# A change to a kernel

A Trainium2 kernel in raw Bass. Each change is traced through the code before it is run; then its result is given, and at the end why.

## The inputs

From the reference program:

~~~python
D_MODEL = 1024
BATCH = 1
SEQ = 256
DEPTH = 2
CHUNK = 64
EPS = 1e-6
GM_WIDTH = 1024
GM_GROUPS = 4
GM_BLOCK = 128
MLA_HEADS = 8
MLA_NOPE = 128
MLA_ROPE = 64
MLA_VDIM = 128
MLA_QK_DIM = MLA_NOPE + MLA_ROPE
MLA_Q_RANK = 384
MLA_KV_RANK = 256
MLA_WIDTH = MLA_HEADS * MLA_VDIM
ROPE_THETA = 10000.0
Q_BLOCK = 128
LRU_WIDTH = 1280
LRU_BLOCKS = 16
LRU_BW = LRU_WIDTH // LRU_BLOCKS
LRU_C = 8.0
CONV_W = 4
IN_SIZES = (GM_WIDTH, GM_WIDTH, GM_WIDTH, MLA_Q_RANK, MLA_KV_RANK, MLA_ROPE, MLA_WIDTH,
            LRU_WIDTH, LRU_WIDTH, D_MODEL, D_MODEL, D_MODEL)
N_IN = sum(IN_SIZES)
N_A = DEPTH // 2
N_B = DEPTH - N_A
POOL_WINDOWS = (2, 4, 8, 16)
POOL_GROUP = D_MODEL // len(POOL_WINDOWS)
N_HEADS = 16
HEAD_DIM = 64
N_KV_GROUPS = 4
HEADS_PER_GROUP = N_HEADS // N_KV_GROUPS
CMP_STRIDE = 16
CMP_LEN = 2 * CMP_STRIDE
CMP_HIDDEN = 128
SLC_BLOCK = 64
N_SELECT = 16
WINDOW = 512
Q_BLOCK_2 = 64
N_BRANCH = 3
ROPE_THETA_2 = 500000.0
ROT_DIM = HEAD_DIM // 4
D_FF = 2816
def setup_inputs(seed=0):
    out = dict(first_inputs(seed))
    for name, value in second_inputs(seed + 1).items():
        if name != "x":
            out[name + "_2"] = value
    return out
def setup_inputs(seed=0):
    import zlib
    import numpy as np
    out = dict(_drawn_inputs(seed))
    spreads = {}
    factors = {'gm_ln_g': 4.464,
     'gm_ln_b': 4.127,
     'gm_bs': 3.979,
     'mla_q_norm_g': 8.0,
     'mla_kv_norm_g': 8.0,
     'lru_b_a': 42.332,
     'lru_b_x': 24.612,
     'norm_kv_2': 8.0,
     'cmp_pos_k_2': 8.0,
     'cmp_pos_v_2': 4.129,
     'ffn_conv_b_2': 4.882,
     'norm_ple_2': 8.0}
    for name, (base, spread) in spreads.items():
        noise = np.random.default_rng([zlib.crc32(name.encode()), seed]).standard_normal(out[name].shape)
        drawn = base * np.exp(spread * noise) if base else spread * noise
        out[name] = __import__('jax').numpy.asarray(drawn.astype(out[name].dtype))
    for name, factor in factors.items():
        out[name] = (out[name] * factor).astype(out[name].dtype)
    return out
~~~

## The kernel

This version passes the check below. Parts that the changes do not touch are left out, as marked.

~~~python
import math
from collections import defaultdict
from contextlib import ExitStack
import numpy as np
import concourse.bass as bass
from concourse import mybir
F32 = mybir.dt.float32
F32R = mybir.dt.float32r
I32 = mybir.dt.int32
ACT = mybir.ActivationFunctionType
ALU = mybir.AluOpType
AX = mybir.AxisListType
P = 128
D = 1024
TOK = 256
TT = TOK // P
KT = D // P
# ... lines 18 to 24 left out
LT = LRU // P
# ... lines 26 to 38 left out
SW = 256
PIECE = 1024
RING = 6
SHIFT = 16
# ... lines 43 to 48 left out
ROW2 = {}
_at = 2 * P
for _name, _n in (("mix", L * KT), ("kv", KT), ("ffn", L * KT), ("ple", L * KT), ("posk", 16), ("posv", 16)):
    ROW2[_name] = _at
# ... lines 53 to 80 left out
SLOTS = STEPS = weight_slots()
PROJ_C = [(0, 2), (2, 4), (6, 4)]
DOWN = [(0, 2)] + [(2 + 4 * n, 4) for n in range(5)]
# ... lines 84 to 88 left out
def halves(k):
    return (0, (k + 1) // 2), ((k + 1) // 2, k)
# ... lines 91 to 144 left out
ROW = {}
# ... lines 146 to 164 left out
    def value(self, key, more=0):
        return self.n[key] + more
    def given(self, key, k=1):
        self.n[key] += k
        return k
    def taken(self, key, k=1):
        self.n[key] += k
        return self.n[key]
    def bank(self, ring, j=0):
        return (self.n[ring] + j) % 4 + (0 if ring == "J" else 4)
    def turn(self, ring, j=0):
        return (self.n[ring] + j) // 4 + 1
    def go(self, key, k):
        self.n[key] += k
def program(nc, slots, ins, out):
    ctx = ExitStack()
    with ctx:
# ... lines 182 to 191 left out
        def kb(n):
# ... lines 193 to 203 left out
        h_hi = sb("h_hi", [P, KT, TOK], F32R)
        h_lo = sb("h_lo", [P, KT, TOK], F32R)
        m = sb("m", [P, KT, TOK])
        w_hi = [sb(f"w_hi{b}", [P, PIECE + SHIFT], F32R) for b in range(RING)]
        landing = overlay([(f"raw{b}", [P, PIECE + SHIFT], F32) for b in range(RING)])
        raw = [landing[f"raw{b}"] for b in range(RING)]
        w_lo = [sb(f"w_lo{b}", [P, PIECE + SHIFT], F32R) for b in range(RING)]
        hf = sb("hf", [P, 2, TOK])
        o = overlay(
# ... lines 213 to 237 left out
            [kb(17), ("ident_r", [P, P], F32R), ("causal_r", [P, P], F32R), ("rtmp", [P, 2, TOK], F32),
             ("om", [P, 2, TT, 256], F32), ("otmp", [P, 2, 256], F32), ("Tc", [P, TT, NH, 16], F32)],
            [kb(28), ("q2", [P, KT, TOK], F32), ("kr2", [P, 4, TOK], F32), ("kz", [P, 2, 4, 2, TOK], F32),
             ("h2_hi", [P, KT, TOK], F32R), ("h2_lo", [P, KT, TOK], F32R), ("gtT", [P, TOK], F32), ("tcT", [P, NG, TOK], F32),
             kb(1), ("w1", [P, 2, 16, P], F32), ("cc", [P, 2 * NG + 1, TOK], F32), ("w2", [P, 2, P], F32), ("ge", [P, 4, 60], F32),
             ("ang", [P, 4, TOK], F32), ("vcz", [P, NG, 256], F32)],
            [kb(56), ("t1T", [P, 4, 4, P], F32), ("t0T", [P, 4, 2, P], F32)],
            [kb(78), ("T1", [P, 2, 4, 2, TOK], F32), ("T0", [P, 2, 4, 2, P], F32)],
            [kb(103), (None, [P, 496], F32), ("TcP", [P, TT, NH, 32], F32)],
        )
        ps = [ctx.enter_context(nc.psum_tensor(f"bank{b}", [P, 512], F32)) for b in range(8)]
        sems = {n: ctx.enter_context(nc.semaphore(n)) for n in (
            [f"raw_full{b}" for b in range(RING)] + ["hi_done", "w_split", "w_begun"]
            + [f"full{b}" for b in range(8)] + [f"free{b}" for b in range(8)]
            + ["const_in", "const_first", "x_in0", "x_in1", "post_in", "final_in", "rows_zero", "rows_in", "rows_first", "rows_pool", "par_ready", "x_part", "sq_part",
               "sq_bias", "root", "inverse", "xs_ready",
               "h_hi_done", "h_ready", "act_part", "dve_step", "act_step", "conv_ready", "cq_raw", "cq_f", "c_hi_done",
               "c_ready", "ms_c", "rstd_c", "kr_raw", "kr_ready", "qr_raw", "q_ready", "kv_ready", "gate_zero",
               "gate_in", "gate_used", "attn_dead", "s_ready", "p_exp", "p_ready", "pT_ready", "zb_ready", "y_f",
               "y_hi_done", "y_ready", "yc_f", "yc_hi_done", "yc_ready", "ln_sq", "ln_rstd", "m_hi_done", "v_ready", "ln_in", "ws_in", "wsT_ready", "vn_ready", "u_dead", "ln_part",
               "tanh_ready", "gates_ready", "sqrt_ask", "sqrt_done", "m_f", "m_ready", "gate_ready", "decay_part",
# ... lines 259 to 265 stand in the diff
        q, qr, kn, vm, kr, krz, xc, zc = o["q"], o["qr"], o["kn"], o["vm"], o["kr"], o["krz"], o["xc"], o["zc"]
        S1, S0, p0T, p1T, zb, yb_hi, yb_lo = (o[k] for k in ("S1", "S0", "p0T", "p1T", "zb", "yb_hi", "yb_lo"))
        vT, lng, lnb, uz, yc_hi, yc_lo = (o[k] for k in ("vT", "lng", "lnb", "uz", "yc_hi", "yc_lo"))
        rec = o["rec"]
# ... lines 270 to 277 left out
        y2_hi, y2_lo, ua, ug, sg = (o[k] for k in ("y2_hi", "y2_lo", "ua", "ug", "sg"))
# ... lines 279 to 288 left out
        def piece_of(slot, half):
            piece = 2 * slot + half
            k0, k1 = halves(SLOTS[slot][0])[half]
            return piece, piece % RING, (k1 - k0) * SLOTS[slot][1]
        def weights(t, slot, b, size=PIECE):
            first = place(slot) if b % 2 == 0 else SHIFT - place(slot)
            return t[b][:, first:first + size]
# ... lines 296 to 298 left out
        def _(sp):
            w = Walk(sp, "sp")
            def load(j, src):
# ... lines 302 to 304 left out
                for half, (k0, k1) in enumerate(halves(k)):
                    piece, b, size = piece_of(slot, half)
                    if piece >= RING:
                        sp.wait_ge(sems["w_begun"], piece - RING + 2)
                    sp.dma_start(weights(raw, slot, b, size).rearrange("p (k n) -> p k n", n=n), src[:, k0:k1, :])\
                        .then_inc(sems[f"raw_full{b}"], 16)
            def load_query(j, src):
                for half, (c0, c1) in enumerate(((0, NOPE), (NOPE, QKD))):
                    piece, b, size = piece_of(w.n["S"] + j, half)
                    sp.wait_ge(sems["w_begun"], piece - RING + 2)
# ... lines 315 to 325 left out
            for l in range(L):
# ... lines 327 to 349 left out
                def wide_square(label, t, c0):
                    for n in range(2):
                        for k in range(2):
                            load(k, rows_of(t, l, k * 4 * P, 4, c0 + n * 512, 512))
                        w.go("S", 2)
# ... lines 355 to 404 left out
            for t in range(TT):
                for half in range(2):
                    cols = slice(half * 512, (half + 1) * 512)
                    sp.wait_ge(sems["out_ready"], 2 * t + half + 1)
                    sp.dma_start(out[0, t * P:(t + 1) * P, cols], m_t[:, t, cols]).then_inc(sems["stored"], 16)
            sp.wait_ge(sems["stored"], 2 * 16 * TT)
        def layer_rows(l, name):
# ... lines 412 to 414 left out
            src = ins[key][l]
# ... lines 416 to 418 left out
        def credit(pool):
            pool.sem_inc(sems["b_used"], 1)
            pool.sem_inc(sems["f_ready"], 2)
            for b in range(8):
                pool.sem_inc(sems[f"free{b}"], 1)
        @block.gpsimd
        def _(pool):
# ... lines 426 to 438 left out
            def row(first, n, src):
                pool.dma_start(rows[first % P:first % P + n, first // P, :], src).then_inc(sems["rows_in"], 16)
# ... lines 441 to 455 left out
            for l in range(L):
# ... lines 457 to 461 left out
                for g, t in enumerate((ins["lru_w_a"], ins["lru_w_x"])):
                    for pair, r, rb, nr, cc, cb, ncol, b in gate_pieces():
                        src = t[bass.ds(l, 1), b:b + 9:8, rb:rb + nr, cb:cb + ncol].rearrange("a h i j -> i (a h) j")
                        pool.dma_start(wg[r:r + nr, g, :, pair, cc:cc + ncol], src).then_inc(sems["gate_in"], 16)
# ... lines 466 to 480 left out
            pool.dma_start(pool_a[:, :, :], ins["shape_constants"][:, NCONST:NCONST + 4 * 3 * P]
                           .rearrange("p (g n) -> p g n", g=4)).then_inc(sems["pool_in"], 16)
            pool.dma_start(scale_b[:, :], ins["pool_scale_2"].rearrange("l n -> (l n)").partition_broadcast(P))\
                .then_inc(sems["pool_in"], 16)
# ... lines 485 to 495 left out
            pool.memset(vcz[:, :, :], 0.0).then_inc(sems["nsa_zero"], w.given("nsa_zero"))
            pool.wait_ge(sems["nsa_zero"], w.value("nsa_zero"))
# ... lines 498 to 503 left out
        def _(pe):
            w = Walk(pe, "pe")
            def half_ready(slot, half):
                piece, b, _ = piece_of(slot, half)
                pe.wait_ge(sems["w_split"], piece + 1)
                return b
            def begun(mm):
                mm.then_inc(sems["w_begun"], w.given("w_begun"))
            def three(out_, lh, ll, rh, rl, start, stop, begins=False):
                first = pe.matmul(out_, lh, rh, start=start, stop=False)
                if begins:
                    begun(first)
                pe.matmul(out_, lh, rl, start=False, stop=False)
                return pe.matmul(out_, ll, rh, start=False, stop=stop)
            def plain(c0, width=P):
                return lambda t, k, n: t[:, k * n + c0:k * n + c0 + width]
            def features(j, job, cols, act, k0=0, start=True, stop=True, ready=None, tiles=KT,
# ... lines 521 to 524 left out
                banks = [w.bank("J", job + t) for t in range(len(cols))]
                if start:
                    for t, bank in enumerate(banks):
                        pe.wait_ge(free[bank], w.turn("J", job + t))
                parts = [(half, k, ka) for half, (ka, kb) in enumerate(halves(k_tiles)) if half in only
                         for k in range(ka, kb)]
                for half, k, ka in parts:
                    if k == ka:
                        b = half_ready(slot, half)
                    if ready:
                        pe.wait_ge(sems[ready], w.value(ready, k0 + k + 1 - tiles))
                    for t, col in enumerate(cols):
# ... lines 537 to 540 left out
                        if k == parts[-1][1] and stop:
                            mm.then_inc(sems[f"full{banks[t]}"], 1)
            def queries(j, job):
                slot = w.n["S"] + j
                for half, n in ((0, 2), (1, 1)):
                    banks = [w.bank("J", job + 2 * half + t) for t in range(n)]
                    for t, bank in enumerate(banks):
                        pe.wait_ge(free[bank], w.turn("J", job + 2 * half + t))
                    b = half_ready(slot, half)
                    for k in range(3):
                        for t, bank in enumerate(banks):
                            at = (k * n + t) * P
                            mm = three(acc(bank), weights(w_hi, slot, b)[:, at:at + P], weights(w_lo, slot, b)[:, at:at + P],
# ... lines 554 to 556 left out
            def tokens(j, job, act, k0=0, start=True, stop=True, ready=None, tiles=KT, only=(0, 1)):
                slot = w.n["S"] + j
                k_tiles, n = SLOTS[slot]
                banks = [w.bank("J", job + t) for t in range(TT)]
                if start and 0 in only:
                    for t, bank in enumerate(banks):
                        pe.wait_ge(free[bank], w.turn("J", job + t))
                for half in only:
                    ka, kb = halves(k_tiles)[half]
                    b = half_ready(slot, half)
                    for k in range(ka, kb):
                        if ready:
                            pe.wait_ge(sems[ready], w.value(ready, k0 + k + 1 - tiles))
                        for t in range(TT):
                            hi, lo = (a[:, k0 + k, t * P:(t + 1) * P] for a in act)
                            cols = slice((k - ka) * n, (k - ka + 1) * n)
                            mm = three(ps[banks[t]][:, 0:n], hi, lo, weights(w_hi, slot, b)[:, cols], weights(w_lo, slot, b)[:, cols],
# ... lines 574 to 585 stand in the diff
                            b = half_ready(slot, half)
                            first_piece = (j, half) == (parts[0][0], 0)
                            for k in range(ka, kb):
                                hi, lo = (a[:, k0 + k, t * P:(t + 1) * P] for a in act)
                                cols = slice((k - ka) * n, (k - ka + 1) * n)
                                mm = three(ps[bank][:, 0:n], hi, lo, weights(w_hi, slot, b)[:, cols], weights(w_lo, slot, b)[:, cols],
                                           k0 + k == 0, (j, k) == (parts[-1][0], k_tiles - 1),
                                           k == ka and first_piece == (t == 0))
                    mm.then_inc(sems[f"full{bank}"], 1)
            def wide_square(label, act, ready=None, in_turn=False):
                for n in range(2):
                    if n and in_turn:
                        tokens_in_turn([(0, 0), (1, 4)], 2, act)
                    else:
                        for k in range(2):
                            tokens(k, 2 * n, act, k0=4 * k, start=k == 0, stop=k == 1, ready=None if n else ready)
                    w.go("S", 2)
                w.go("J", 4)
            def side(j=0):
                b = w.bank("K", j)
                pe.wait_ge(free[b], w.turn("K", j))
                return b
            def filled(ins, b):
                ins.then_inc(sems[f"full{b}"], 1)
                w.go("K", 1)
            def turn_token(t, src):
                for k in range(KT):
                    b = w.bank("K", k % 4)
                    if t == 0 and k < 4:
                        pe.wait_ge(free[b], w.turn("K", k % 4))
                    if src is not x and k % 4 == 0:
                        pe.wait_ge(sems["xs_ready"], w.taken("xs_ready"))
                    at = (k // 4) * TOK + t * P
                    mm = pe.transpose(ps[b][:, at:at + P], src[:, t, k * P:(k + 1) * P], c["ident"])
                    if t == TT - 1 and k >= 4:
                        mm.then_inc(sems[f"full{b}"], 1)
# ... lines 622 to 629 stand in the diff
                b = side()
                for n, src in enumerate(blocks):
                    mm = pe.transpose(ps[b][:, n * P:(n + 1) * P], src, c["ident"])
                filled(mm, b)
            def keys_values(j, job, act):
                slot = w.n["S"] + j
                bs_ = [half_ready(slot, half) for half in range(2)]
                hi, lo = ([weights(t, slot, b).rearrange("p (h n) -> p h n", h=4) for b in bs_] for t in (w_hi, w_lo))
                for t in range(4):
                    bank = w.bank("J", job + t)
                    pe.wait_ge(free[bank], w.turn("J", job + t))
                    for k in range(2):
                        mm = three(acc(bank), hi[k][:, t, 0:NOPE], lo[k][:, t, 0:NOPE],
                                   act[0][:, k, :], act[1][:, k, :], k == 0, k == 1)
                    mm.then_inc(sems[f"full{bank}"], 1)
                for t in range(TT):
                    bank = w.bank("J", job + 4 + t)
                    pe.wait_ge(free[bank], w.turn("J", job + 4 + t))
                    for k in range(2):
                        mm = three(ps[bank][:, :], act[0][:, k, t * P:(t + 1) * P], act[1][:, k, t * P:(t + 1) * P],
                                   hi[k][:, :, NOPE:2 * P], lo[k][:, :, NOPE:2 * P], k == 0, k == 1, t == TT - 1)
                    mm.then_inc(sems[f"full{bank}"], 1)
# ... lines 652 to 662 stand in the diff
                    w.go("S", 2), w.go("J", 4)
                    if l == i == 0:
                        pe.wait_ge(sems["rows_in"], 16 * (ROW_LOADS - len(LAYER_ROWS)))
                        for u in range(3):
# ... lines 667 to 672 left out
                for job, t0, n in ((6, 0, 3), (7, 3, 2)):
                    b = w.bank("J", job)
                    pe.wait_ge(free[b], w.turn("J", job))
# ... lines 676 to 681 left out
                for t in range(LT):
                    rep, o_ = t // 5, t % 5
                    near = [(n, i_) for n, (oo, i_) in enumerate(PAIRS) if oo == o_]
                    for g in range(2):
                        b = side()
# ... lines 687 to 791 left out
                for n in range(2):
                    for j, (k, tiles) in enumerate(PROJ_C):
                        if n == 1 and j == 2:
                            turn_merged(0)
                        tokens(j, 2 * n, (yc_hi, yc_lo), k0=k, start=j == 0, stop=j == 2,
                               ready=None if n else "yc_ready", tiles=LT)
# ... lines 798 to 812 left out
            def ple_product(l):
                pe.wait_ge(sems["p_ready2"], l + 1)
                bs_ = [half_ready(w.n["S"], half) for half in range(2)]
                for u, (n, t) in enumerate(QUARTERS):
                    bank = w.bank("J", u)
                    pe.wait_ge(free[bank], w.turn("J", u))
                    for k in range(2):
                        hi, lo = (a[:, 2 * l + k, t * P:(t + 1) * P] for a in (p_hi, p_lo))
                        cols = slice(n * 512, (n + 1) * 512)
# ... lines 822 to 830 left out
            def pooled(g):
# ... lines 832 to 834 left out
                for t in range(TT):
                    for k in range(2):
                        pe.wait_ge(sems["h_ready"], w.value("h_ready", 2 * g + k + 1 - KT))
                        slot = w.n["S"]
                        cols = slice((2 * (g % 2) + k) * SW, (2 * (g % 2) + k + 1) * SW)
                        tok = slice(t * P, (t + 1) * P)
                        mm = three(ps[bank][:, t * SW:(t + 1) * SW], h_hi[:, 2 * g + k, tok], h_lo[:, 2 * g + k, tok],
                                   weights(w_hi, slot, b)[:, cols], weights(w_lo, slot, b)[:, cols], k == 0, k == 1, g % 2 == 0 and t == 0 and k == 0)
# ... lines 843 to 846 left out
            pe.wait_ge(sems["pool_in"], 32)
            for u, (n, t) in enumerate(TOKEN_MAJOR):
# ... lines 849 to 852 left out
                for f in range(2):
                    g = 2 * n + f
                    o_ = ps[bank][:, f * SW:(f + 1) * SW]
                    for k in range(t + 1):
                        mm = pe.matmul(o_, pool_a[:, g, (t + k) * P:(t + k + 1) * P], pt[:, k, g * SW:(g + 1) * SW],
# ... lines 858 to 863 stand in the diff
                turn_x()
                for i in range(FT // 2):
                    features(0, 0, TWO, h, ready="h_ready")
                    features(1, 2, TWO, h)
                    w.go("S", 2), w.go("J", 4)
                w.go("f_ready", FT)
                for n in range(2):
                    for j, (k, tiles) in enumerate(DOWN[:4] if n else DOWN):
# ... lines 872 to 885 stand in the diff
                assert w.n["K"] == k0 + NSA_AT[name], name
                return side()
            def score_job(name):
                if name not in LATE_SCORES:
                    return job(name)
# ... lines 891 to 897 left out
            def emptied(name):
                if name in LATE_SCORES:
                    b = w.bank("J", LATE_SCORES[name])
                    pe.wait_ge(free[b], w.turn("J", LATE_SCORES[name]) + 1)
                    return
# ... lines 903 to 909 stand in the diff
            pe.wait_ge(sems["pos_set"], 2)
            pe.wait_ge(sems["cc_ready"], w.taken("cc_ready"))
            b = job("hidden")
            for n in range(2):
# ... lines 914 to 916 left out
            filled(mm, b)
            for u in range(2):
                b = job(f"keys{u}")
# ... lines 920 to 922 left out
                filled(mm, b)
            for j in (4, 5):
                tokens(j, 2 * j, h)
            w.go("S", 6), w.go("J", 12)
            h2 = (h2_hi, h2_lo)
            pe.wait_ge(sems["h2_ready"], KT)
# ... lines 929 to 932 left out
            b = job("kc")
# ... lines 934 to 990 left out
            def combine2(g):
                b = score_job(f"C{g}")
                pe.wait_ge(sems["o_ready"], 2 * g + 2)
# ... lines 994 to 1000 left out
            def project2(groups, order, turn=None):
                for g in groups:
                    pe.wait_ge(sems["o_split"], g + 1)
                    for half in range(2):
# ... lines 1005 to 1007 left out
                        for at, (n, t) in enumerate(order):
# ... lines 1009 to 1013 left out
                            cols = slice(n * 512, (n + 1) * 512)
# ... lines 1015 to 1031 left out
            pe.wait_ge(sems["masks_r"], 1)
# ... lines 1033 to 1052 left out
            pe.wait_ge(sems["tc_done"], 1)
# ... lines 1054 to 1077 left out
        def _(act):
            w = Walk(act, "act")
            def hi(j, half, ahead=2):
                slot = w.n["S"] + j + ahead
                if slot < len(SLOTS):
                    piece, b, size = piece_of(slot, half)
                    act.wait_ge(sems[f"raw_full{b}"], landed(piece))
                    act.copy(weights(w_hi, slot, b, size), weights(raw, slot, b, size)).then_inc(sems["hi_done"], 1)
# ... lines 1086 to 1112 left out
            def root(t):
                act.wait_ge(sems["sq_part"], w.value("sq_part"))
                act.wait_ge(sems["sq_bias"], w.taken("sq_bias"))
                act.activation(st[:, 6 + t:7 + t], st[:, 2 * t + 1:2 * t + 2], ACT.Sqrt, bias=st[:, 4 + t:5 + t],
                               scale=1.0 / D).then_inc(sems["root"], w.given("root"))
            def split_h(gain, keep=None):
                for k in range(KT):
                    b = w.bank("K", k % 4)
                    if k < 4:
                        act.wait_ge(full[b], w.turn("K", k))
                    else:
                        act.wait_ge(sems["h_ready"], w.value("h_ready", k - 3))
                    act.activation(h_hi[:, k, :], ps[b][:, (k // 4) * TOK:(k // 4 + 1) * TOK], ACT.Identity, scale=gain(k))\
                        .then_inc(sems["h_hi_done"], w.given("h_hi_done"))
                w.go("h_ready", KT)
                if keep:
                    keep()
                    act.wait_ge(sems["h_ready"], w.value("h_ready"))
                    for k in range(4):
                        act.activation(m[:, k:k + 5:4, :], ps[w.bank("K", k)][:, :].rearrange("p (a n) -> p a n", a=2),
                                       ACT.Identity).then_inc(free[w.bank("K", k)], 1)
# ... lines 1134 to 1139 stand in the diff
            act.wait_ge(sems["const_first"], 16)
            preload(ACT.Sqrt)
            for t in range(TT):
                act.wait_ge(sems[f"x_in{t}"], 16)
                for n in range(2):
                    square_x(n, t)
            hi(0, 0, ahead=0), hi(0, 1, ahead=0)
            w.go("K", 1)
            split_h(lambda k: vec(0, "pre", k))
            hi(1, 0, ahead=0), hi(1, 1, ahead=0)
# ... lines 1150 to 1159 left out
            for l in range(L):
                if l:
                    split_h(lambda k: vec(l, "pre", k))
                    hi(-1, 0), hi(-1, 1)
                for i in range(5):
# ... lines 1165 to 1169 left out
                    for n in range(2):
                        hi(0, n)
                        first_of("J", n, xc[:, dyn(i, 2, n), :], ACT.Identity,
                                 bias=par[:, bass.ds(l * P + (i * 2 + (ROW["cb"] + n)), 1)],
                                 scale=par[:, bass.ds(l * P + (i * 2 + (ROW["cw"] + 3 * LT + n)), 1)])
# ... lines 1175 to 1178 left out
                job = 0
                for j, nt in enumerate((2, 1, 2)):
                    for n in range(2):
                        hi(j, n)
                    for n in range(nt):
                        b = w.bank("J", job)
                        act.wait_ge(full[b], w.turn("J", job))
                        act.activation(m[:, job, :], acc(b), ACT.Square).then_inc(sems["cq_raw"], w.given("cq_raw"))
# ... lines 1187 to 1194 left out
                for t in range(LT):
# ... lines 1196 to 1211 left out
                    act.activation(R[:, t, :], R[:, t, :], ACT.Tanh,
                                          scale=decay[:, bass.ds(l, 1), t])\
# ... lines 1214 to 1370 left out
            def col(r, n=1):
                return par[:, bass.ds(r, n)]
# ... lines 1373 to 1385 left out
            def ffn(l):
# ... lines 1387 to 1392 left out
                for i in range(FT // 2):
                    for s, (dst, c0) in enumerate(((ua, 0), (ug, FT))):
                        for n in range(2):
# ... lines 1396 to 1398 left out
                            first_of("J", 2 * s + n, dst[:, n, :], ACT.Identity,
                                     bias=col(i * 2 + (conv_row(l, 3) + c0 + n)),
                                     scale=col(i * 2 + (conv_row(l, 2) + c0 + n)))
# ... lines 1402 to 1405 left out
                    for n in range(2):
                        act.wait_ge(sems["f_f"], w.taken("f_f"))
                        act.copy(y2_hi[:, dyn(i, 2, n), :], ua[:, n:n + 1, :])\
                            .then_inc(sems["f_hi_done"], w.given("f_hi_done"))
                    w.go("S", 2), w.go("J", 4)
                for n in range(2):
                    for j in range(5 if n else 6):
                        hi(j, 0), hi(j, 1)
                    if n == 0:
                        preload(ACT.Sqrt)
                    for t in range(1 if n else TT):
# ... lines 1417 to 1424 stand in the diff
                    hi(0, 0), hi(0, 1)
                    if n:
                        for t in range(TT):
                            square_part(0, t)
                    else:
                        hi(1, 0), hi(1, 1)
                    for t in range(TT):
                        if n == 0:
                            act.wait_ge(sems["inverse"], w.value("root", t - 1))
                        evac("J", 2 * n + t, G_t[:, t, n * 512:(n + 1) * 512], ACT.Sigmoid, width=512,
                             scale=st[:, 10 + t:11 + t])
# ... lines 1436 to 1445 left out
            k0 = w.n["K"]
            def at(name):
                return NSA_AT[name] - (w.n["K"] - k0)
# ... lines 1449 to 1452 left out
            act.copy(causal_r[:, :], c["causal1"][:, P:TOK]).then_inc(sems["masks_r"], 1)
# ... lines 1454 to 1457 left out
            for j in range(6):
# ... lines 1459 to 1463 left out
                for n in range(2):
# ... lines 1465 to 1467 left out
                    if j < 2:
                        for g_ in range(2):
                            src = ps[b][64 * g_:64 * g_ + 64, 0:TOK]
# ... lines 1471 to 1493 left out
            act.wait_ge(sems["nsa_zero"], 1)
# ... lines 1495 to 1505 left out
            def exps2(g):
                r = g % 2
                for i in range(6):
                    b = w.bank(*score_ring(f"S{g}.{i}"))
                    act.wait_ge(sems["t_max"], w.taken("t_max"))
                    for a in range(2 if i < 4 else 4):
                        if i < 4:
                            dst, src, e = T1[:, r, i, a, :], ps[b][:, a * TOK:(a + 1) * TOK], 8 + 2 * i + a
                        else:
                            dst, src, e = T0[:, r, 2 * (i - 4) + a // 2, a % 2, :], ps[b][:, a * P:(a + 1) * P], 4 * (i - 4) + a
# ... lines 1516 to 1536 left out
            act.wait_ge(sems["tc_ready"], 1)
            act.activation(Tc[:, :, :, :], Tc[:, :, :, :], ACT.Exp).then_inc(sems["tc_exp"], 1)
# ... lines 1539 to 1561 left out
        def _(dve):
            w = Walk(dve, "dve")
            def lo(j, half, ahead=2):
                slot = w.n["S"] + j + ahead
                if slot < len(SLOTS):
                    piece, b, size = piece_of(slot, half)
                    dve.wait_ge(sems["hi_done"], piece + 1)
                    dve.tensor_tensor(weights(w_lo, slot, b, size), weights(raw, slot, b, size), weights(w_hi, slot, b, size).bitcast(F32),
                                      ALU.subtract).then_inc(sems["w_split"], 1)
# ... lines 1571 to 1578 left out
            def scaled_x(t):
                inverse(t)
                for half in range(2):
                    cols = slice(half * 512, (half + 1) * 512)
                    dve.tensor_scalar(G_t[:, t, cols], x[:, t, cols], st[:, 8 + t:9 + t], None, ALU.mult)\
# ... lines 1584 to 1588 left out
            def low_h(gain, keep=False, between=None):
                for k in range(KT):
                    b = w.bank("K", k % 4)
                    if between and k == 4:
                        between()
                    dve.wait_ge(sems["h_hi_done"], w.taken("h_hi_done"))
                    dve.scalar_tensor_tensor(h_lo[:, k, :], ps[b][:, (k // 4) * TOK:(k // 4 + 1) * TOK], gain(k),
                                             h_hi[:, k, :].bitcast(F32), ALU.mult, ALU.subtract)\
                        .then_inc(sems["h_ready"], w.given("h_ready"))
                if not keep:
                    dve.wait_ge(sems["h_ready"], w.value("h_ready"))
# ... lines 1600 to 1605 stand in the diff
                dve.tensor_tensor(x[:, t, n * 512:(n + 1) * 512], x[:, t, n * 512:(n + 1) * 512], ps[b][:, :], ALU.add)\
                    .then_inc(free[b], 1)
            def dyn(i, k, n):
                return bass.ds(i * k + n, 1)
# ... lines 1610 to 1618 left out
            lo(0, 0, ahead=0)
            low_h(lambda k: vec(0, "pre", k), between=lambda: lo(0, 1, ahead=0))
            lo(1, 0, ahead=0), lo(1, 1, ahead=0)
# ... lines 1622 to 1674 left out
            for l in range(L):
# ... lines 1676 to 1802 left out
                def low_y(t, lo_part, hi_part):
                    dve.wait_ge(sems["y_hi_done"], w.taken("y_hi_done"))
                    dve.tensor_tensor(lo_part[:, t, :], hf[:, t % 2, :], hi_part[:, t, :].bitcast(F32),
                                             ALU.subtract).then_inc(sems["y_ready"], w.given("y_ready"))
# ... lines 1807 to 1910 left out
                def set_merged(n, t):
                    b = w.bank("J", t)
                    cols = slice(n * 512, (n + 1) * 512)
                    dve.wait_ge(full[b], w.turn("J", t))
                    dve.tensor_tensor(m_t[:, t, cols], G_t[:, t, cols], ps[b][:, :], ALU.mult).then_inc(free[b], 1)
                def add_merged(n, t, j=None):
                    j = t if j is None else j
                    b = w.bank("J", j)
                    cols = slice(n * 512, (n + 1) * 512)
                    both = hf[:, :, :].rearrange("p a n -> p (a n)")
                    dve.wait_ge(full[b], w.turn("J", j))
                    dve.tensor_tensor(both, G_t[:, t, cols], ps[b][:, :], ALU.mult).then_inc(free[b], 1)
                    dve.wait_ge(free[b], w.turn("J", j) + 1)
                    return dve.tensor_tensor(m_t[:, t, cols], m_t[:, t, cols], both, ALU.add)
                def low_merged(n):
                    for u in range(2):
# ... lines 1927 to 1933 left out
                        dve.sem_inc(sems["m_ready"], w.given("m_ready", 2))
# ... lines 1935 to 1977 left out
                def add_y(n, t):
                    b = w.bank("J", 2 * n + t)
                    dve.wait_ge(free[b], w.turn("J", 2 * n + t) + 1)
                    cols = slice(n * 512, (n + 1) * 512)
# ... lines 1982 to 2004 left out
            def col(r, n=1):
                return par[:, bass.ds(r, n)]
# ... lines 2007 to 2013 left out
            dve.wait_ge(sems["pool_in"], 32)
# ... lines 2015 to 2034 left out
            def ffn(l, finish):
# ... lines 2036 to 2041 left out
                for i in range(FT // 2):
                    for s, (u_, c0) in enumerate(((ua, 0), (ug, FT))):
                        for n in range(2):
                            lo(s, n)
                        for n in range(2):
                            dve.wait_ge(sems["act_part"], w.taken("act_part"))
                            b = w.bank("J", 2 * s + n)
                            for d in (1, 2):
                                ins_ = dve.scalar_tensor_tensor(u_[:, n, d:TOK], ps[b][:, 0:TOK - d],
                                                                col(i * 2 + (conv_row(l, 2 - d) + c0 + n)),
# ... lines 2052 to 2060 left out
                    for n in range(2):
                        dve.wait_ge(sems["f_hi_done"], w.taken("f_hi_done"))
                        t = dyn(i, 2, n)
                        dve.tensor_tensor(y2_lo[:, t, :], ua[:, n:n + 1, :], y2_hi[:, t, :].bitcast(F32),
                                                 ALU.subtract).then_inc(sems["f_ready"], w.given("f_ready"))
                    w.go("S", 2), w.go("J", 4)
                for n in range(2):
                    for j in range(5 if n else 6):
                        lo(j, 0), lo(j, 1)
                    if n:
                        biases()
# ... lines 2072 to 2082 stand in the diff
                    if n:
                        biases()
                    else:
                        lo(1, 0), lo(1, 1)
                        if l == 0:
                            position_terms()
                    for t in range(TT):
                        cols = slice(n * 512, (n + 1) * 512)
                        dve.wait_ge(free[w.bank("J", 2 * n + t)], w.turn("J", 2 * n + t) + 1)
                        dve.tensor_tensor(m_t[:, t, cols], G_t[:, t, cols], m_t[:, t, cols], ALU.mult)\
                            .then_inc(sems["dve_step"], w.given("dve_step"))
                        dve.wait_ge(sems["dve_step"], w.value("dve_step"))
                        dve.tensor_tensor(x[:, t, cols], x[:, t, cols], m_t[:, t, cols], ALU.add)\
# ... lines 2096 to 2101 left out
            def position_terms():
                dve.memset(cc[:, NG, :], 0.0).then_inc(sems["dve_step"], w.given("dve_step"))
                dve.wait_ge(sems["dve_step"], w.value("dve_step"))
                for n, key in enumerate(("posk", "posv")):
                    dve.tensor_copy(cc[:, NG, 32 * n:32 * n + 32:2], col(ROW2[key], 16)).then_inc(sems["pos_set"], 1)
# ... lines 2107 to 2131 left out
            rest, parts = 2 * math.pi, []
# ... lines 2133 to 2136 left out
            src = 0
            for part in parts:
# ... lines 2139 to 2141 left out
                src = 1
# ... lines 2143 to 2160 left out
            def low_h2(tiles):
                for t in tiles:
                    dve.wait_ge(sems["h_hi_done"], w.taken("h_hi_done"))
                    dve.scalar_tensor_tensor(h2_lo[:, t, :], m[:, t, :], col(ROW2["mix"] + KT + t),
                                             h2_hi[:, t, :].bitcast(F32), ALU.mult, ALU.subtract)\
                        .then_inc(sems["h2_ready"], w.given("h2_ready"))
# ... lines 2167 to 2233 left out
            def maxima(g, which=range(6)):
                r = g % 2
                for i in which:
# ... lines 2237 to 2239 left out
                    if i < 4:
                        dst, src = nm[:, r, 8 + 2 * i:10 + 2 * i], ps[b][:, :].rearrange("p (a k) -> p a k", a=2)
                    else:
                        dst, src = nm[:, r, 4 * (i - 4):4 * (i - 4) + 4], ps[b][:, :].rearrange("p (a k) -> p a k", a=4)
                    dve.tensor_reduce(dst, src, AX.X, ALU.max, negate=True).then_inc(sems["t_max"], w.given("t_max"))
# ... lines 2245 to 2259 left out
                    dve.tensor_copy(dst, ps[b][:, :]).then_inc(free[w.bank("K", at(f"X{g}.{n}"))], 1)
            def weigh2(g):
                r = g % 2
                for qt in (1, 0):
                    b = w.bank("K", at(f"V{g}.{qt}"))
                    dve.wait_ge(full[b], w.turn("K", at(f"V{g}.{qt}")))
                    dve.wait_ge(sems["o_ready"], w.value("o_ready"))
# ... lines 2267 to 2271 left out
                    dve.tensor_tensor(om[:, r, qt, :], otmp[:, 0, :], otmp[:, 1, :], ALU.add)\
                        .then_inc(sems["o_ready"], w.given("o_ready"))
            def low_o(g):
# ... lines 2275 to 2282 left out
                dve.sem_inc(sems["o_split"], 1)
# ... lines 2284 to 2305 left out
            dve.tensor_tensor(tc32, tc32, cm[:, :].unsqueeze(2).to_broadcast([P, 32, 16]), ALU.subtract)\
                .then_inc(sems["tc_ready"], 1)
            w.go("S", 4), w.go("J", 8)
            maxima(2, range(2))
            dve.wait_ge(sems["tc_exp"], 1)
# ... lines 2311 to 2316 left out
            dve.tensor_tensor(TcP[:, :, :, 0:16].rearrange("p t h k -> p (t h) k"), tc32,
                              cm[:, :].unsqueeze(2).to_broadcast([P, 32, 16]), ALU.mult).then_inc(sems["tc_done"], 1)
# ... lines 2319 to 2345 left out
            def final(t):
                dve.wait_ge(sems["final_in"], 16)
                inverse(t)
                for half in range(2):
                    cols = slice(half * 512, (half + 1) * 512)
# ... lines 2351 to 2354 left out
def kernel(**inputs):
# ... lines 2356 to 2361 left out
    for name in INPUTS:
        a = _np.ascontiguousarray(inputs[name])
        arrays[f"in_{name}"] = a
        ins[name] = nc.dram_tensor(f"in_{name}", a.shape, _mybir.dt.from_np(a.dtype), kind="ExternalInput").ap()
    a = shape_constants()
    arrays["in_shape_constants"] = a
    ins["shape_constants"] = nc.dram_tensor("in_shape_constants", a.shape, _mybir.dt.float32, kind="ExternalInput").ap()
# ... lines 2369 to 2372 left out
~~~

## The check

Each version is built for the chip and then run in the instruction-level simulator with its race detector on. The run must end, and the outputs must be finite and agree with the reference within bounds. A version can fail by a data race, a semaphore race, a deadlock, NaN or inf, wrong values, a read of memory that it has not written, or a refusal by the build. The simulator fills memory that was never written with NaN and refuses most reads of bytes that still belong to an earlier tile.

## Change 1, to the kernel above

~~~diff
--- before.py
+++ after.py
@@ -259,7 +259,7 @@
                "out_ready", "stored", "b_used"] + ["p_in_done", "pf_ready", "p_hi_done", "p_ready2", "nsa_in", "pos_ready", "sin_ready", "f_f", "f_hi_done", "f_ready",
                "sg_ready", "u_f", "u_hi_done", "u_ready", "hn_ready", "cc_ready", "hid_ready", "gelu_ask", "gelu_done",
                "ge_ready", "kc_ready", "vc_ready", "k2_ready", "q2_ready", "t_ready", "t_exp", "t_done", "o_hi_done",
-               "o_split", "final_ready", "nsa_zero", "masks_r", "h2_ready", "t_max", "tc_ready", "tc_exp", "tc_done", "o_ready", "pool_in", "pos_set"])}
+               "o_split", "final_ready", "nsa_zero", "masks_r", "h2_ready", "t_max", "tc_ready", "tc_exp", "tc_done", "o_ready", "pool_in", "pos_set", "ht_hi", "ht_ready"])}
         full, free = ([sems[f"{k}{b}"] for b in range(8)] for k in ("full", "free"))
         c = {k: cst[:, a:b] for k, (a, b) in CONST.items()}
         R, I, cqv, c_hi, c_lo, wg = o["R"], o["I"], o["cqv"], o["c_hi"], o["c_lo"], o["wg"]
@@ -574,12 +574,14 @@
                                        start and k == 0, stop and k == k_tiles - 1, k == ka and t == 0)
                             if stop and k == k_tiles - 1:
                                 mm.then_inc(sems[f"full{banks[t]}"], 1)
-            def tokens_in_turn(parts, job, act):
+            def tokens_in_turn(parts, job, act, between=None):
                 for t in range(TT):
                     bank = w.bank("J", job + t)
                     if parts[0][1] == 0:
                         pe.wait_ge(free[bank], w.turn("J", job + t))
                     for j, k0 in parts:
+                        if between and (t, j) == (1, parts[1][0]):
+                            between()
                         slot = w.n["S"] + j
                         k_tiles, n = SLOTS[slot]
                         for half, (ka, kb) in enumerate(halves(k_tiles)):
@@ -622,8 +624,16 @@
             def turned_all():
                 w.go("K", KT // 2)
                 w.go("h_ready", KT)
-            def turn_x():
+            def busy(b, n):
+                for _ in range(n):
+                    pe.transpose(ps[b][:, 0:P], c["ident"], c["ident"])
+            def turn_x(ahead=0, between=0):
                 for t in range(TT):
+                    n = between if t else ahead
+                    if n:
+                        b = w.bank("J", -4)
+                        pe.wait_ge(free[b], w.turn("J", -4) + 1)
+                        busy(b, n)
                     turn_token(t, G_t)
                 turned_all()
             def transposes(blocks):
@@ -652,11 +662,12 @@
             h = (h_hi, h_lo)
             TWO = [plain(0), plain(P)]
             pe.wait_ge(sems["const_first"], 16)
+            busy(0, 24)
             pe.wait_ge(sems["rows_first"], 16 * len(FIRST_ACT))
             pe.wait_ge(sems["rows_pool"], 16 * len(FIRST_POOL))
             transposes([rows[:, 0, :]])
             for l in range(L):
-                turn_x()
+                turn_x(between=16 if l else 0)
                 for i in range(5):
                     features(0, 0, TWO, h, ready="h_ready")
                     features(1, 2, TWO, h)
@@ -858,6 +869,41 @@
                                        start=k == 0, stop=k == t)
                 mm.then_inc(sems[f"full{bank}"], 1)
             w.go("J", 4)
+            def first_tile():
+                pe.wait_ge(free[w.bank("J", 2)], w.turn("J", 2) + 1)
+                turn_tile(0)
+            def turn_tile(t):
+                for odd in range(2):
+                    b = side()
+                    for n in range(4):
+                        k = 2 * n + odd
+                        mm = pe.transpose(ps[b][:, n * P:(n + 1) * P], x[:, t, k * P:(k + 1) * P], c["ident"])
+                    filled(mm, b)
+            def gate_by_token():
+                at = w.n["ht_ready"]
+                banks = [w.bank("J", t) for t in range(TT)]
+                def piece(half, t):
+                    slot = w.n["S"]
+                    b = half_ready(slot, half)
+                    ka, kb = halves(SLOTS[slot][0])[half]
+                    if half == 0:
+                        pe.wait_ge(free[banks[t]], w.turn("J", t))
+                    for k in range(ka, kb):
+                        pe.wait_ge(sems["ht_ready"], at + KT * t + k + 1)
+                        tok, cols = slice(t * P, (t + 1) * P), slice((k - ka) * 512, (k - ka + 1) * 512)
+                        three(ps[banks[t]][:, :], h_hi[:, k, tok], h_lo[:, k, tok], weights(w_hi, slot, b)[:, cols],
+                              weights(w_lo, slot, b)[:, cols], k == 0, False, k == ka and (half == 0) == (t == 0))
+                piece(0, 0)
+                pe.wait_ge(free[w.bank("J", -1)], w.turn("J", -1) + 1)
+                turn_tile(1)
+                piece(1, 0)
+                piece(0, 1)
+                piece(1, 1)
+                w.go("ht_ready", 2 * KT)
+                tokens(1, 0, h, k0=4, start=False, ready="ht_ready")
+                w.go("S", 2)
+                tokens_in_turn([(0, 0), (1, 4)], 2, h)
+                w.go("S", 2), w.go("J", 4)
             def ffn(l):
                 if l:
                     ple_product(1)
@@ -872,14 +918,10 @@
                         tokens(j, 2 * n, (y2_hi, y2_lo), k0=k, start=j == 0, stop=j == 5,
                                ready=None if n else "f_ready", tiles=FT)
                     if n:
-                        tokens_in_turn([(4, DOWN[4][0]), (5, DOWN[5][0])], 2, (y2_hi, y2_lo))
+                        tokens_in_turn([(4, DOWN[4][0]), (5, DOWN[5][0])], 2, (y2_hi, y2_lo), first_tile)
                     w.go("S", 6)
                 w.go("J", 4)
-                for t in range(TT):
-                    pe.wait_ge(free[w.bank("J", t - 2)], w.turn("J", t - 2) + 1)
-                    turn_token(t, x)
-                turned_all()
-                wide_square("ple", h, "h_ready", in_turn=True)
+                gate_by_token()
             ffn(0)
             k0 = w.n["K"]
             def job(name):
@@ -903,7 +945,7 @@
                 n = k0 + NSA_AT[name]
                 pe.wait_ge(free[n % 4 + 4], n // 4 + 2)
             assert w.n["K"] == k0 + NSA_AT["norm0"]
-            turn_x()
+            turn_x(ahead=14)
             for j in range(4):
                 features(j, 2 * j, TWO, h, ready=None if j else "h_ready")
             pe.wait_ge(sems["nsa_in"], NSA_IN)
@@ -1134,6 +1176,18 @@
                     for k in range(4):
                         act.wait_ge(free[w.bank("K", k)], w.turn("K", k) + 1)
                 w.go("K", KT // 2)
+            def split_token(t, gain):
+                for k in range(KT):
+                    b = w.bank("K", k % 2)
+                    if k < 2:
+                        act.wait_ge(full[b], w.turn("K", k))
+                    else:
+                        act.wait_ge(sems["ht_ready"], w.value("ht_ready", k - 1))
+                    at = (k // 2) * P
+                    act.activation(h_hi[:, k, t * P:(t + 1) * P], ps[b][:, at:at + P], ACT.Identity, scale=gain(k))\
+                        .then_inc(sems["ht_hi"], w.given("ht_hi"))
+                w.go("ht_ready", KT)
+                w.go("K", 2)
             act.wait_ge(sems["rows_zero"], 1)
             for name, n in FIRST_ACT:
                 act.dma_start(rows[ROW[name]:ROW[name] + n, 0, :], layer_rows(0, name)).then_inc(sems["rows_first"], 16)
@@ -1417,8 +1471,10 @@
                         square_bank(n, t, 2 * n + t)
                     w.go("S", 6)
                 w.go("J", 4)
-                split_h(lambda k: col(ROW2["ple"] + l * KT + k))
-                hi(-1, 0), hi(-1, 1)
+                split_token(0, lambda k: col(ROW2["ple"] + l * KT + k))
+                hi(-1, 0)
+                split_token(1, lambda k: col(ROW2["ple"] + l * KT + k))
+                hi(-1, 1)
                 square_bank(1, 1, -1)
                 preload(ACT.Sigmoid)
                 for n in range(2):
@@ -1600,6 +1656,17 @@
                     for k in range(4):
                         dve.sem_inc(free[w.bank("K", k)], 1)
                 w.go("K", KT // 2)
+            def low_token(t, gain):
+                for k in range(KT):
+                    b = w.bank("K", k % 2)
+                    at, tok = (k // 2) * P, slice(t * P, (t + 1) * P)
+                    dve.wait_ge(sems["ht_hi"], w.taken("ht_hi"))
+                    dve.scalar_tensor_tensor(h_lo[:, k, tok], ps[b][:, at:at + P], gain(k), h_hi[:, k, tok].bitcast(F32),
+                                             ALU.mult, ALU.subtract).then_inc(sems["ht_ready"], w.given("ht_ready"))
+                dve.wait_ge(sems["ht_ready"], w.value("ht_ready"))
+                for k in range(2):
+                    dve.sem_inc(free[w.bank("K", k)], 1)
+                w.go("K", 2)
             def add_x_bank(n, t, u):
                 b = w.bank("J", u)
                 dve.wait_ge(full[b], w.turn("J", u))
@@ -2072,11 +2139,13 @@
                     for t in range(TT):
                         add_x_bank(n, t, 2 * n + t)
                         if (n, t) == (1, 0):
+                            low_token(0, lambda k: col(ROW2["ple"] + l * KT + k))
                             inverse(0, at=10)
                     w.go("S", 6)
                 w.go("J", 4)
-                low_h(lambda k: col(ROW2["ple"] + l * KT + k))
-                lo(-1, 0), lo(-1, 1)
+                lo(-1, 0)
+                low_token(1, lambda k: col(ROW2["ple"] + l * KT + k))
+                lo(-1, 1)
                 inverse(1, at=10)
                 for n in range(2):
                     lo(0, 0), lo(0, 1)
~~~

### Trace

1. The hunks in order.
- Semaphores `ht_hi`, `ht_ready` are added.
- `tokens_in_turn` gains `between`, called at `(t, j) == (1, parts[1][0])`.
- `busy(b, n)` transposes `ident` into `ps[b][:, 0:P]`; `turn_x(ahead, between)` runs it on bank `("J", -4)` after `free >= turn + 1`.
- `busy(0, 24)` on bank 0 after `const_first`; `turn_x(between=16)` for l = 1.
- `first_tile`, `turn_tile` (two K banks per token tile) and `gate_by_token` replace the transposes and `wide_square("ple")` in `ffn`.
- `turn_x(ahead=14)` at norm0.
- ACT `split_token` writes `h_hi` per token tile; `hi(-1, 0)`, `hi(-1, 1)` are interleaved.
- DVE `low_token` writes `h_lo` and frees two K banks; `lo(-1, *)` are interleaved.

2. Counts. K advances 2 + 2 on PE, ACT and DVE, equal to the old `KT // 2`. The ple part no longer advances `h_ready` or `h_hi_done` on any of the three engines: PE loses `turned_all`, ACT `split_h`, DVE `low_h`. `ht_ready` advances 16 per ffn everywhere. `w_begun` in `gate_by_token`: `piece(0, 0)` and `piece(1, 1)` signal, giving two for slot S; `tokens` gives two and `tokens_in_turn` two per slot. The totals match.

3. Ring order, with S the first ple slot. `w_begun` reaching p + 2 lets SP overwrite the raw ring slot of piece p, and the w_hi and w_lo copies follow. Signal 2S + 1 comes at `piece(0, 0)` and releases piece 2S − 1, all of whose readers are earlier matmuls. Signal 2S + 2 comes at the first matmul of `piece(1, 1)` and releases piece 2S, last read in `piece(0, 1)`, which is earlier. The Trainium skill, TensorE: Matmul & The Clock Gate, states that matmuls complete in program order, so the release is sound.

4. Can the moved ACT and DVE work deadlock? ACT issues `hi(j, *)` for j = 0..4 at n = 1 (down slots up to +6), `square_bank(1, 0, 2)`, then `split_token(0)`, which waits on K banks filled inside `between`. PE calls `first_tile` after t = 0 has gone through parts 4 and 5 and t = 1 through part 4. It waits `free[J2] >= turn + 1`, given by `add_x_bank(1, 0, 2)`, which needs only `full[J2]` from t = 0. DVE runs `low_token(0)`, `inverse(0)`, then `add_x_bank(1, 1, 3)`, whose bank PE fills after `first_tile`. No cycle there.
`hi(-1, 0)` is piece 2S + 2 and needs `w_begun >= 2S − 2`. The down slots' last `tokens_in_turn` signals once at t = 0 (2S − 3) and three times at t = 1, reaching 2S without the ple part. `hi(-1, 1)` needs 2S − 1. `piece(0, 0)` needs `w_split >= 2S + 1`, made by `lo(4, 0)` earlier. DVE order after bank 3: `lo(-1, 0)`, `low_token(1)`; ACT: `hi(-1, 0)`, `split_token(1)`. PE's `turn_tile(1)` waits `free[J −1]` from `add_x_bank(1, 1, 3)`. Every wait is reachable.

5. `x` reads by `turn_tile`. Tile 0: `free[J2] >= turn + 1` comes from the add into `x[:, 0, 512:1024]`, as in the removed loop with `t − 2` after `go("J", 4)`. The n = 0 add is covered because PE waited on later banks as before. Tile 1 waits on `("J", -1)`, the same bank as the removed wait.

6. PSUM in `split_token` and `low_token`. ACT at k reads bank k % 2, columns `(k // 2) * P`, matching PE's `k = 2 * n + odd`. For k ≥ 2 ACT waits `ht_ready >= base + k − 1`, meaning DVE has finished k − 2 on that bank; DVE at k waits `ht_hi` for k. While DVE reads bank k % 2, ACT works on the other bank. DVE frees both only after `ht_ready` reaches base + 8, and the next `turn_token` waits on those frees.

7. J banks in `gate_by_token`. `piece(0, 0)` waits `free[J0] >= turn`. ACT's late `square_bank(1, 1, -1)` reads under a name whose body is left out; the call keeps its place after the split, and bank J −1 is next written by `tokens_in_turn` at job 3, as before. `tokens(1, 0, h, k0=4, start=False, ready="ht_ready")` waits for value − 8 + 4 + k + 1, that is at + 13..16: tile 1, k = 4..7. It stops at k = 3 and fills both banks. `start` is set at k == 0 once per bank.

8. Does writing `h_hi` earlier overtake its readers? Earlier readers are the up-projection matmuls, before the down matmuls; ACT's write follows `full` of a later PE transpose. DVE's `low_h` reads of `h_hi` came before `h_ready`, which PE waited for. Closed by `act.wait_ge(full[b], ...)`. `inverse(0, at=10)` only moves later, and the sigmoid still waits on `inverse`.

9. `busy(0, 24)`. It reads `c["ident"]` after `const_first`, a wait the real `transposes` also relies on for `ident`. Bank 0 has had no access. Its first J use has `start=True`, which clears the bits and overwrites. No other engine touches bank 0 before `full0`.

10. `turn_x(ahead=14)` at norm0. After `gate_by_token`, J −4 is the ple job 0 bank. Its reader is `evac("J", 0, ...)`, and DVE's `wait_ge(free[...], turn + 1)` shows that evac gives the free. `busy` waits for exactly that value, and evac does not depend on the stalled PE. The fourteen writes overlap each other on PE only; the Trainium skill, PSUM, states PSUM writes land in issue order. The later `features` starts with `start=True` on the same bank.

11. `turn_x(between=16)` for l = 1. J −4 is job 0 of the last four J jobs of layer 0. `add_y` waits `free >= turn + 1` on banks `2 * n + t`, so job 0's bank is emptied before `x` is updated, and `turn_token(0)` already waited on `xs_ready`. The wait is met. The lines that evacuate the bank are left out. No counter is moved by `busy`.

12. Semaphore steps. `ht_hi` is raised by ACT only and `ht_ready` by DVE only. The DVE `sem_inc` on `free` follows a wait on its own completions. `hi_done` and `w_split` keep piece order.

13. Weighing. No certain fault was found. The riskiest new access is `busy` into the J −4 bank, closed by `pe.wait_ge(free[b], w.turn("J", -4) + 1)`; next is ACT and DVE alternating on K banks, closed by the `ht_ready` wait with `k - 1`. The version is expected to pass.

Verdict before the run: it passes the check (chance of passing: 77 in 100).

### Result

The version passed the check. It also gave the right result on a Trainium2 chip.

## Why change 1 passed

A near version failed with a data race:

~~~text
PsumBankConflict: PSUM bank conflict (core 0): Activation READ(bank6) and the earlier PE WRITE(bank6) both use PSUM bank 6, partitions 0-31, and nothing orders them: the earlier instruction is PE instruction #6216 and engine Activation is only synchronized with PE instructions through #6212.
Prior Instruction I-8467 :  PE Matmult out=[dt.float32@bank6_set+256:[[512, 128], [1, 128]]] in=[dt.float32@cst_set:[[1733, 128], [1, 128]], dt.float32@x_set+512:[[2048, 128], [1, 128]]] start_tensor_calc=True stop_tensor_calc=True is_transpose=True tile_size=(128, 128) tile_position=(0, 0)  update:S[xt_ready]++1
[cut]
~~~

From that version to this one (the hunks that bear on the fault; 3 others are left out):

~~~diff
--- before.py
+++ after.py
@@ -620,6 +620,4 @@
                     at = (k // 4) * TOK + t * P
                     mm = pe.transpose(ps[b][:, at:at + P], src[:, t, k * P:(k + 1) * P], c["ident"])
-                    if told:
-                        mm.then_inc(sems[told], w.given(told))
                     if t == TT - 1 and k >= 4:
                         mm.then_inc(sems[f"full{b}"], 1)
@@ -874,5 +872,12 @@
             def first_tile():
                 pe.wait_ge(free[w.bank("J", 2)], w.turn("J", 2) + 1)
-                turn_token(0, x, "xt_ready")
+                turn_tile(0)
+            def turn_tile(t):
+                for odd in range(2):
+                    b = side()
+                    for n in range(4):
+                        k = 2 * n + odd
+                        mm = pe.transpose(ps[b][:, n * P:(n + 1) * P], x[:, t, k * P:(k + 1) * P], c["ident"])
+                    filled(mm, b)
             def gate_by_token():
                 at = w.n["ht_ready"]
@@ -1175,14 +1179,14 @@
             def split_token(t, gain):
                 for k in range(KT):
-                    b = w.bank("K", k % 4)
-                    if t == 0:
-                        act.wait_ge(sems["xt_ready"], w.taken("xt_ready"))
-                    elif k < 4:
+                    b = w.bank("K", k % 2)
+                    if k < 2:
                         act.wait_ge(full[b], w.turn("K", k))
-                    at = (k // 4) * TOK + t * P
+                    else:
+                        act.wait_ge(sems["ht_ready"], w.value("ht_ready", k - 1))
+                    at = (k // 2) * P
                     act.activation(h_hi[:, k, t * P:(t + 1) * P], ps[b][:, at:at + P], ACT.Identity, scale=gain(k))\
                         .then_inc(sems["ht_hi"], w.given("ht_hi"))
-                if t:
-                    w.go("K", KT // 2)
+                w.go("ht_ready", KT)
+                w.go("K", 2)
             act.wait_ge(sems["rows_zero"], 1)
             for name, n in FIRST_ACT:
@@ -1655,14 +1659,13 @@
             def low_token(t, gain):
                 for k in range(KT):
-                    b = w.bank("K", k % 4)
-                    at, tok = (k // 4) * TOK + t * P, slice(t * P, (t + 1) * P)
+                    b = w.bank("K", k % 2)
+                    at, tok = (k // 2) * P, slice(t * P, (t + 1) * P)
                     dve.wait_ge(sems["ht_hi"], w.taken("ht_hi"))
                     dve.scalar_tensor_tensor(h_lo[:, k, tok], ps[b][:, at:at + P], gain(k), h_hi[:, k, tok].bitcast(F32),
                                              ALU.mult, ALU.subtract).then_inc(sems["ht_ready"], w.given("ht_ready"))
-                if t:
-                    dve.wait_ge(sems["ht_ready"], w.value("ht_ready"))
-                    for k in range(4):
-                        dve.sem_inc(free[w.bank("K", k)], 1)
-                    w.go("K", KT // 2)
+                dve.wait_ge(sems["ht_ready"], w.value("ht_ready"))
+                for k in range(2):
+                    dve.sem_inc(free[w.bank("K", k)], 1)
+                w.go("K", 2)
             def add_x_bank(n, t, u):
                 b = w.bank("J", u)
~~~

The weakest place is the new per-token handoff of the K banks from PE to ScalarE. `turn_tile` writes four transposes into a bank, and `filled(mm, b)` raises `full` only on the fourth. `split_token` opens each bank with `act.wait_ge(full[b], w.turn("K", k))` for `k < 2`, so PE has left the bank before ScalarE reads it.

The near version signalled `xt_ready` after every transpose of tile 0, and for that tile ScalarE read bank `k % 4` at once. The message shows PE writing `bank6_set+256` from `x_set+512`: k = 4 of tile 0, column `(k // 4) * TOK` = 256. ScalarE is synchronized only through #6212, four before #6216, so its read is likely k = 0, columns 0:128 of bank 6.

The rule is in the message and in the Trainium skill, PSUM — Partial Sum Buffer: two engines on one bank and quadrant collide even at disjoint columns. The two agree. The `k % 4` layout also stands in the passing kernel's `split_h`, which is protected by its wait on `full`, raised only at `t == TT - 1 and k >= 4`.

With two banks per tile, the `ht_ready` wait at `k - 1` keeps ScalarE off the bank until VectorE has finished k − 2; its removal was not run.

The trace in hindsight. Step 6 came closest: it closed ScalarE against VectorE on the K banks. It did not state that `full` follows a bank's fourth transpose, the order the near version lacked; steps 4 and 8 cite that wait for other purposes, and step 13 ranked `busy` first.

Step 4 is false in "down slots up to +6": the down slots are +0 to +5, and `hi(4, *)` reaches +6, the first ple slot.

Steps 5 and 7 rested on "as before", step 7 also on the left-out `square_bank`. Steps 9, 10 and 11 rested on left-out lines (other users of bank 0, `evac`, the end of layer 0). The pass with the race detector on settles these for the check.

To carry over. When a change lets ScalarE or VectorE start reading PSUM earlier, check that the reader's wait follows the last PE write that can be in flight in that bank and quadrant, not only the write of its own columns. Check too that the two readers take turns on the bank.
